# A change to a kernel

A Trainium2 kernel in Tile. Each change is traced through the code before it is run; then its result is given, and at the end why.

## The reference

~~~python
import math
import jax, jax.numpy as jnp
from jax import lax
import numpy as np
D_MODEL = 1024
BATCH = 1
SEQ = 256
DEPTH = 2
N_META = 16
N_MIXERS = 2
POOL_WINDOWS = (2, 4, 8, 16)
N_POOL_GROUPS = len(POOL_WINDOWS)
POOL_GROUP = D_MODEL // N_POOL_GROUPS
DIFF_HEAD_DIM = 64
DIFF_HEADS = D_MODEL // (2 * DIFF_HEAD_DIM)
D_FF = 256 * ((8 * D_MODEL // 3 + 255) // 256)
Q_BLOCK = 128
EPS = 1e-6
N_POOL_LAYERS = (DEPTH + 1) // 2
N_ATTN_LAYERS = DEPTH // 2
kernel_name = 'hybrid_pool_diffattn_macaron'
def rmsnorm(x, g):
    xf = x.astype(jnp.float32)
    y = xf * lax.rsqrt(jnp.mean(xf * xf, axis=-1, keepdims=True) + EPS)
    return (y * g.astype(jnp.float32)).astype(x.dtype)
def swiglu(h, w1, w3, w2):
    return (jax.nn.silu(h @ w1) * (h @ w3)) @ w2
def lambda_init_fn(layer_idx):
    return 0.8 - 0.6 * math.exp(-0.3 * layer_idx)
def causal_multiscale_pool(h, w, b, scale):
    bsz, L, D = h.shape
    hf = h.astype(jnp.float32)
    cs = jnp.pad(jnp.cumsum(hf, axis=1), ((0, 0), (1, 0), (0, 0)))
    hg = hf.reshape(bsz, L, N_POOL_GROUPS, POOL_GROUP)
    csg = cs.reshape(bsz, L + 1, N_POOL_GROUPS, POOL_GROUP)
    t = jnp.arange(L)
    pooled = []
    for g, win in enumerate(POOL_WINDOWS):
        lo = jnp.maximum(t + 1 - win, 0)
        cnt = (t + 1 - lo).astype(jnp.float32)
        pooled.append((csg[:, 1:, g] - csg[:, lo, g]) / cnt[None, :, None])
    pooled = jnp.stack(pooled, axis=2)
    diff = (pooled - hg).astype(h.dtype)
    y = jnp.einsum('blgc,gcd->blgd', diff, w) + b
    return y.reshape(bsz, L, D) * scale
def diff_attention(h, w_qkv, w_o, lq1, lk1, lq2, lk2, subln_g, lambda_init):
    bsz, L, D = h.shape
    H, d = DIFF_HEADS, DIFF_HEAD_DIM
    q, k, v = jnp.split(h @ w_qkv, 3, axis=-1)
    q = q.reshape(bsz, L, H, 2, d)
    k = k.reshape(bsz, L, H, 2, d)
    v = v.reshape(bsz, L, H, 2 * d)
    lam = (jnp.exp(jnp.sum(lq1.astype(jnp.float32) * lk1.astype(jnp.float32)))
           - jnp.exp(jnp.sum(lq2.astype(jnp.float32) * lk2.astype(jnp.float32)))
           + lambda_init)
    n_blk = -(-L // Q_BLOCK)
    Lp = n_blk * Q_BLOCK
    qb = jnp.pad(q, ((0, 0), (0, Lp - L), (0, 0), (0, 0), (0, 0)))
    qb = qb.reshape(bsz, n_blk, Q_BLOCK, H, 2, d).transpose(1, 0, 2, 3, 4, 5)
    key_pos = jnp.arange(L)
    neg = jnp.finfo(jnp.float32).min
    def block(args):
        qi, i = args
        s = jnp.einsum('bqhcd,bkhcd->bhcqk', qi, k).astype(jnp.float32) * (d ** -0.5)
        qpos = i * Q_BLOCK + jnp.arange(Q_BLOCK)
        mask = key_pos[None, :] <= qpos[:, None]
        p = jax.nn.softmax(jnp.where(mask, s, neg), axis=-1)
        a = p[:, :, 0] - lam * p[:, :, 1]
        return jnp.einsum('bhqk,bkhe->bqhe', a.astype(v.dtype), v)
    o = lax.map(block, (qb, jnp.arange(n_blk)))
    o = o.transpose(1, 0, 2, 3, 4).reshape(bsz, Lp, H, 2 * d)[:, :L]
    o = rmsnorm(o, subln_g) * (1.0 - lambda_init)
    return o.reshape(bsz, L, H * 2 * d) @ w_o
def setup_inputs(seed: int = 0) -> dict:
    key = jax.random.key(seed)
    ks = jax.random.split(key, 20)
    f32 = jnp.float32
    nrm = lambda k, s, sc: jax.random.normal(k, s, f32) * sc
    gain = lambda k, s: 1.0 + 0.02 * jax.random.normal(k, s, f32)
    NP, NA = N_POOL_LAYERS, N_ATTN_LAYERS
    return {
        'x': jax.random.normal(ks[0], (BATCH, SEQ, D_MODEL), f32),
        'meta_tokens': nrm(ks[1], (N_META, D_MODEL), 1.0),
        'ffn_norm_pre': gain(ks[2], (DEPTH, 2, D_MODEL)),
        'ffn_norm_post': gain(ks[3], (DEPTH, 2, D_MODEL)),
        'ffn_w1': nrm(ks[4], (DEPTH, 2, D_MODEL, D_FF), D_MODEL ** -0.5),
        'ffn_w3': nrm(ks[5], (DEPTH, 2, D_MODEL, D_FF), D_MODEL ** -0.5),
        'ffn_w2': nrm(ks[6], (DEPTH, 2, D_FF, D_MODEL), D_FF ** -0.5),
        'mix_norm_pre': gain(ks[7], (DEPTH, D_MODEL)),
        'mix_norm_post': gain(ks[8], (DEPTH, D_MODEL)),
        'pool_w': nrm(ks[9], (NP, N_POOL_GROUPS, POOL_GROUP, POOL_GROUP), POOL_GROUP ** -0.5),
        'pool_b': nrm(ks[10], (NP, N_POOL_GROUPS, POOL_GROUP), 0.01),
        'pool_scale': 1.0 + 0.1 * jax.random.normal(ks[11], (NP, D_MODEL), f32),
        'attn_w_qkv': nrm(ks[12], (NA, D_MODEL, 3 * D_MODEL), D_MODEL ** -0.5),
        'attn_w_o': nrm(ks[13], (NA, D_MODEL, D_MODEL), D_MODEL ** -0.5),
        'attn_lambda_q1': nrm(ks[14], (NA, DIFF_HEAD_DIM), 0.1),
        'attn_lambda_k1': nrm(ks[15], (NA, DIFF_HEAD_DIM), 0.1),
        'attn_lambda_q2': nrm(ks[16], (NA, DIFF_HEAD_DIM), 0.1),
        'attn_lambda_k2': nrm(ks[17], (NA, DIFF_HEAD_DIM), 0.1),
        'attn_subln': gain(ks[18], (NA, 2 * DIFF_HEAD_DIM)),
    }
def reference(x, meta_tokens, ffn_norm_pre, ffn_norm_post, ffn_w1, ffn_w3, ffn_w2,
              mix_norm_pre, mix_norm_post, pool_w, pool_b, pool_scale,
              attn_w_qkv, attn_w_o, attn_lambda_q1, attn_lambda_k1, attn_lambda_q2,
              attn_lambda_k2, attn_subln):
    bsz = x.shape[0]
    meta = jnp.broadcast_to(meta_tokens[None].astype(x.dtype), (bsz, N_META, x.shape[-1]))
    h = jnp.concatenate([meta, x], axis=1)
    for i in range(DEPTH):
        f = swiglu(rmsnorm(h, ffn_norm_pre[i, 0]), ffn_w1[i, 0], ffn_w3[i, 0], ffn_w2[i, 0])
        h = h + 0.5 * rmsnorm(f, ffn_norm_post[i, 0])
        hn = rmsnorm(h, mix_norm_pre[i])
        j = i // N_MIXERS
        if i % N_MIXERS == 0:
            m = causal_multiscale_pool(hn, pool_w[j], pool_b[j], pool_scale[j])
        else:
            m = diff_attention(hn, attn_w_qkv[j], attn_w_o[j], attn_lambda_q1[j],
                               attn_lambda_k1[j], attn_lambda_q2[j], attn_lambda_k2[j],
                               attn_subln[j], lambda_init_fn(i))
        h = h + rmsnorm(m, mix_norm_post[i])
        f = swiglu(rmsnorm(h, ffn_norm_pre[i, 1]), ffn_w1[i, 1], ffn_w3[i, 1], ffn_w2[i, 1])
        h = h + 0.5 * rmsnorm(f, ffn_norm_post[i, 1])
    return h[:, N_META:]
_drawn_inputs = setup_inputs
def setup_inputs(seed=0):
    import zlib
    import numpy as np
    out = dict(_drawn_inputs(seed))
    spreads = {}
    factors = {'ffn_norm_post': 3.119,
     'attn_lambda_q1': 200.0,
     'attn_subln': 200.0,
     'mix_norm_pre': 3.01,
     'mix_norm_post': 3.499}
    for name, (base, spread) in spreads.items():
        noise = np.random.default_rng([zlib.crc32(name.encode()), seed]).standard_normal(out[name].shape)
        drawn = base * np.exp(spread * noise) if base else spread * noise
        out[name] = __import__('jax').numpy.asarray(drawn.astype(out[name].dtype))
    for name, factor in factors.items():
        out[name] = (out[name] * factor).astype(out[name].dtype)
    return out
~~~

## The kernel

This version passes the check below. Parts that the changes do not touch are left out, as marked.

~~~python
import math
from contextlib import ExitStack
import concourse.bass as bass
import concourse.tile as tile
from concourse import mybir
from concourse._compat import with_exitstack
from concourse.masks import make_identity
F32 = mybir.dt.float32
F32R = mybir.dt.float32r
AF = mybir.ActivationFunctionType
ALU = mybir.AluOpType
ENG = mybir.EngineType
PSUM = bass.MemoryType.PSUM
P = 128
D = 1024
NK = D // P
NMETA = 16
SEQ = 256
L = NMETA + SEQ
FF = 2816
NB = FF // P
H = 8
HD = 64
EPS = 1e-6
WINDOWS = (2, 4, 8, 16)
NEG = -3.0e38
LAMBDA_INIT = 0.8 - 0.6 * math.exp(-0.3)
UNIT = 1024
W2_CUT = (8, 7, 7)
# ... lines 30 to 47 stand in the diff
        src, n = self.units[u][:2]
        self.raws[u] = self.raw_pool.tile([P, UNIT], F32, tag="raw", name="raw")
# ... lines 50 to 56 stand in the diff
        if u == len(self.units):
            return
# ... lines 59 to 64 stand in the diff
        hi = self.pool.tile([P, UNIT], F32R, tag="whi", name="whi", bufs=WT_BUFS + 1)
        self.nc.scalar.copy(out=hi[:, :n], in_=self.raws[u][:, :n])
        self.parts[u] = [hi, None]
    def split(self, count=1):
        for _ in range(count):
            u = self.done
            if u == len(self.units):
                return
            while self.highs <= min(u + 1, len(self.units) - 1):
# ... lines 74 to 79 stand in the diff
            hi = self.parts[u][0]
            self.nc.vector.tensor_tensor(lo[:, :n], raw[:, :n], hi[:, :n].bitcast(F32), ALU.subtract)
# ... lines 82 to 94 stand in the diff
def trunk(ctx, tc, ht, w13a, w13b, w2t, w2n, wqkva, wqkv, wo, wp, vec, lamv, mask, band, fix, gpost, out):
    nc = tc.nc
    ctx.enter_context(tc.manual_schedule(engines={ENG.PE, ENG.Activation, ENG.DVE, ENG.SP}))
    const = ctx.enter_context(tc.tile_pool(name="const", bufs=1))
    act = ctx.enter_context(tc.tile_pool(name="act", bufs=1))
    raw_pool = ctx.enter_context(tc.tile_pool(name="raw", bufs=RAW_BUFS))
    wt = ctx.enter_context(tc.tile_pool(name="wt", bufs=WT_BUFS))
    tmp = ctx.enter_context(tc.tile_pool(name="tmp", bufs=2))
    units = []
    early = ExitStack()
    bands = early.enter_context(tc.tile_pool(name="bands", bufs=1, side="right")).tile([P, 4, 672], F32R, name="bands")
    def up_units(i, b):
        return [(w13b[i, b - 3, c], 1024) for c in range(2)]
    def ffn_units(i):
        units.extend((w13a[i, k], 768) for k in range(NK))
        for b in range(3, NB):
            units.extend(up_units(i, b))
            if i == 0 and b % 4 == 0 and b < 20:
                units.append((band[:, b // 4 - 1], 672, bands[:, b // 4 - 1]))
        for j in range(NK):
            at = 0
            for m in W2_CUT:
# ... lines 117 to 123 stand in the diff
    units.extend((wqkv[hh, c], 1024) for hh in range(H - 2) for c in range(3))
    units.extend((wo[j], 1024) for j in range(NK))
    units.extend((w13a[3, k], 768) for k in range(NK))
    for b in range(3, NB):
        units.extend(up_units(3, b))
        units.append((w2n[b - 3], 1024))
    units.extend((w2n[b], 1024) for b in range(NB - 3, NB))
    w = Weights(nc, raw_pool, wt, units)
    h = [act.tile([P, L], F32, name=f"h{j}", tag=f"h{j}") for j in range(NK)]
    vt = const.tile([P, C_ALL], F32, name="vt")
    nc.scalar.dma_start(out=vt, in_=vec)
    for j in range(NK):
        nc.sync.dma_start(out=h[j], in_=ht[:, j, :])
        w.load_ahead(j + 1)
    ones = const.tile([P, P], F32, name="ones")
    nc.gpsimd.memset(ones, -0.5 / D)
    ones_e = const.tile([P, P], F32, name="ones_e")
    nc.gpsimd.memset(ones_e, -0.5 / P)
    eps_c = const.tile([P, 1], F32, name="eps_c")
    nc.gpsimd.memset(eps_c, EPS)
    zero_c = const.tile([P, 1], F32, name="zero_c")
    nc.gpsimd.memset(zero_c, 0.0)
    ident = const.tile([P, P], F32, name="ident")
    make_identity(nc, ident)
    dummy = const.tile([P, 1], F32, name="dummy")
    nc.scalar.activation(out=dummy, in_=eps_c, func=AF.Abs_reciprocal_sqrt)
    half = const.tile([P, 32], F32, name="half")
# ... lines 151 to 156 stand in the diff
    def mm3(out_ap, a, b, start, stop):
        nc.tensor.matmul(out_ap, lhsT=a[0], rhs=b[0], start=start, stop=False)
        nc.tensor.matmul(out_ap, lhsT=a[1], rhs=b[0], start=False, stop=False)
        nc.tensor.matmul(out_ap, lhsT=a[0], rhs=b[1], start=False, stop=stop)
    def wcol(parts, c, n=P):
        return parts[0][:, c:c + n], parts[1][:, c:c + n]
    def xcol(x, lo, hi):
        return x[0][:, lo:hi], x[1][:, lo:hi]
    def warm(bank, operand, count, n=256):
        idle = bank()
        for _ in range(count):
            nc.tensor.matmul(idle[:, :n], lhsT=operand[:, 0:P], rhs=operand[:, 0:n], start=True, stop=True)
    def newton(out, y, s, n, off):
        t = tmp.tile([P, L], F32, tag="nt", name="nt", bufs=1)[:, :n]
        nc.vector.tensor_tensor(t, y, y, ALU.mult)
        nc.vector.scalar_tensor_tensor(t, s, off, t, ALU.add, ALU.mult)
        nc.vector.scalar_tensor_tensor(out, t, 1.5, y, ALU.add, ALU.mult)
    def rsqrt_table(s, n, eps, tag, width=L):
        y = tmp.tile([P, width], F32, tag=f"ny{tag}", name="ny", bufs=1)[:, :n]
        nc.scalar.activation(out=y, in_=s, func=AF.Abs_reciprocal_sqrt, scale=-2.0, bias=eps_c if eps else zero_c)
        return y
    def rsqrt(s, n, eps, tag, width=L, ahead=None):
        y = rsqrt_table(s, n, eps, tag, width)
        if ahead is not None:
            table(ahead, y[:, 0:1])
        newton(y, y, s, n, -0.5 * EPS if eps else 0.0)
        return y
# ... lines 184 to 193 stand in the diff
            n = self.n
            for j, (a, b) in enumerate(self.post.ab):
                t = tmp.tile([P, L], F32, tag="rt", name="rt")
                nc.vector.tensor_tensor(t[:, :n], b[:, :n], self.post.y, ALU.mult)
# ... lines 198 to 241 stand in the diff
            nc.scalar.mul(out=hi, in_=h[j], mul=g)
# ... lines 243 to 253 stand in the diff
            self.sq = [None] * NK
# ... lines 255 to 271 stand in the diff
            n = self.n
            sq = tmp.tile([P, L], F32, tag="sq", name="sq", bufs=3)
            nc.scalar.activation(out=sq[:, :n], in_=y, func=AF.Square, scale=scale, bias=bias)
            self.sq[j] = sq
            if add and j < NK - 1:
                self.add(j)
        def add(self, j):
            n, sq = self.n, self.sq[j]
            if self.acc is None:
                self.acc = sq
            else:
                acc = tmp.tile([P, L], F32, tag="pacc", name="pacc")
                nc.vector.tensor_tensor(acc[:, :n], self.acc[:, :n], sq[:, :n], ALU.add)
                self.acc = acc
        def rms(self, bank, eps):
            n = self.n
            s = bank()
            nc.tensor.matmul(s[:, :n], lhsT=ones, rhs=self.acc[:, :n], start=True, stop=False)
            nc.tensor.matmul(s[:, :n], lhsT=ones, rhs=self.sq[NK - 1][:, :n], start=False, stop=True)
            self.s, self.off = s[:, :n], -0.5 * EPS if eps else 0.0
            self.y = rsqrt_table(self.s, n, eps, "r1")
# ... lines 293 to 299 stand in the diff
                for q, n in enumerate(spans):
                    nc.tensor.matmul(us[q][:, :n], lhsT=parts[k][a][:, q * P:(q + 1) * P], rhs=x[:, :n],
                                     start=start, stop=stop)
                start = False
        res.begin()
        ahead = sum(x is not None for x in res.hi)
# ... lines 306 to 322 stand in the diff
            self.parts = {}
        def scale(self, u1):
            a = tmp.tile([P, L], F32, tag="ua", name="ua", bufs=3)
            nc.vector.tensor_tensor(a[:, :self.n], u1[:, :self.n], self.r2[:, :self.n], ALU.mult)
            return a
        def silu(self, a):
# ... lines 329 to 331 left out
        def product(self, b, s, u3):
            n, name = self.n, f"{b}" if self.per_block else ""
            bufs = 1 if self.per_block else 5
            nc.vector.tensor_tensor(s[:, :n], u3[:, :n], s[:, :n], ALU.mult)
            hi = self.pool.tile([P, n], F32R, tag="ghi" + name, name="ghi", bufs=bufs)
            lo = self.pool.tile([P, n], F32R, tag="glo" + name, name="glo", bufs=bufs)
            nc.scalar.copy(out=hi, in_=s[:, :n])
            self.parts[b] = (hi, lo)
            self.left = (lo, s, hi)
        def low(self):
            lo, s, hi = self.left
            nc.vector.tensor_tensor(lo, s[:, :self.n], hi.bitcast(F32), ALU.subtract)
        def group(self, us):
            ss = [self.silu(self.scale(us[2 * b])) for b in range(3)]
            left = []
            for b in range(3):
                self.product(b, ss[b], us[2 * b + 1])
                left.append(self.left)
            w.refill(1)
            for self.left in left:
                self.low()
            w.refill(1)
    def ffn(i, res, ps, post):
        n = L
        def bank():
            return ps.tile([P, 512], F32, tag="bank", name="bank")
        with tc.tile_pool(name=f"ffn{i}", bufs=1, reuse_waits="tile") as gp:
# ... lines 359 to 365 stand in the diff
            gate = Gate(n, r2, gp, True)
            gate.group(us)
            for b in range(3, NB):
                u1, u3 = bank(), bank()
                for c, u in enumerate((u1, u3)):
                    parts = w.take()
                    for k in range(NK):
                        mm3(u[:, :n], wcol(parts, k * P), res.x[k], k == 0, k == NK - 1)
                    if c == 0:
                        s = gate.silu(gate.scale(u1))
                        w.refill(2)
                    else:
                        gate.product(b, s, u3)
                        w.refill(1)
                        gate.low()
            table(AF.Abs_reciprocal_sqrt, gate.s[:, 0:1])
            for j in range(NK):
                y = bank()
                b = 0
                for q, m in enumerate(W2_CUT):
                    parts = w.take()
                    for o in range(m):
                        mm3(y[:, :n], wcol(parts, o * P), gate.parts[b], b == 0, b == NB - 1)
                        b += 1
                    if j < NK - 1 or q == 0:
                        w.refill(2)
                post.squared(j, y[:, :n])
                if j < NK - 1:
                    post.scaled(j, y[:, :n])
                    post.first(j)
            post.rms(bank, False)
            post.scaled(NK - 1, y[:, :n])
    def pool_mix(res, ps, post):
        def bank():
            return ps.tile([P, 512], F32, tag="bank", name="bank")
        tok = ((0, P), (P, 2 * P), (2 * P, L))
        rows = (P, P, NMETA)
        z = [[bank() for _ in rows] for _ in range(2)]
# ... lines 404 to 464 stand in the diff
        lam_t, lp, ls = lam
        def bank():
            return bank_of[0]()
        o_parts = [None] * H
        st = {}
        def evac_q(hh, q):
            qf = ap.tile([P, SEQ], F32, tag="qf", name="qf", bufs=3)
            nc.vector.tensor_tensor(qf, q[:, :SEQ], st["r2"][:, :SEQ], ALU.mult)
            st[hh] = {"q": qf}
        def evac_k(hh, k):
            kf = ap.tile([P, L], F32, tag="kf", name="kf", bufs=3)
            nc.vector.tensor_tensor(kf[:, NMETA:], k[:, :SEQ], st["r2"][:, :SEQ], ALU.mult)
            nc.vector.tensor_tensor(kf[:, :NMETA], k[:, SEQ:L], st["r2"][:, SEQ:L], ALU.mult)
# ... lines 478 to 482 left out
        def scores(hh):
            qf, kf = st[hh]["q"], st[hh]["k"]
            out_s = []
            for c in range(2):
                rows = slice(c * HD, (c + 1) * HD)
                b = bank()
                nc.tensor.matmul(b[:, 0:144], lhsT=qf[rows, :P], rhs=kf[rows, :144], start=True, stop=True)
# ... lines 490 to 521 left out
        def softmax_mix(hh):
            es, sm = st[hh]["es"][0], st[hh]["sm"]
            nc.vector.reciprocal(sm, sm)
            at = []
# ... lines 526 to 532 left out
        def atrans(hh):
# ... lines 534 to 540 left out
            at = ap.tile([P, 3 * P], F32, tag="at", name="at")
# ... lines 542 to 545 left out
        def mix(hh):
            vh = st[hh]["vh"]
            at, am = st[hh]["at"]
# ... lines 549 to 552 left out
            sq = ap.tile([P, SEQ], F32, tag="osq", name="osq")
            nc.scalar.activation(out=sq, in_=o[:, :SEQ], func=AF.Square)
            st[hh]["o"] = (o, sq)
        def norm(hh):
            n = SEQ
            o, sq = st[hh]["o"]
            s = bank()
            nc.tensor.matmul(s[:, :n], lhsT=ones_e, rhs=sq, start=True, stop=True)
            y = ap.tile([P, SEQ], F32, tag="oy", name="oy")
            nc.scalar.activation(out=y, in_=s[:, :n], func=AF.Ln, scale=-2.0, bias=eps_c)
            nc.scalar.activation(out=y, in_=y, func=AF.Exp, scale=-0.5)
            st[hh]["n"] = (s, y)
        def scale_o(hh):
            n = SEQ
# ... lines 567 to 569 left out
            of = ap.tile([P, SEQ], F32, tag="of", name="of")
            nc.vector.scalar_tensor_tensor(of, o[:, :SEQ], subg, y, ALU.mult, ALU.mult)
            hi = ap.tile([P, SEQ], F32R, tag=f"ohi{hh}", name="ohi", bufs=1)
            lo = ap.tile([P, SEQ], F32R, tag=f"olo{hh}", name="olo", bufs=1)
            nc.scalar.copy(out=hi, in_=of)
            nc.vector.tensor_tensor(lo, of, hi.bitcast(F32), ALU.subtract)
            o_parts[hh] = (hi, lo)
        us = [bank() for _ in range(6)]
        spans = [SEQ, L, L] * 2
        s2 = bank()
        nc.vector.memset(s2[:, 300:303], 0.0)
        def sums():
            nc.tensor.matmul(s2[:, :L], lhsT=ones, rhs=res.acc, start=True, stop=True)
# ... lines 583 to 589 stand in the diff
        nc.vector.tensor_tensor(lp, lam_t[:, 0::2, :], lam_t[:, 1::2, :], ALU.mult)
        nc.vector.tensor_reduce(ls, lp, mybir.AxisListType.X, ALU.add)
        nc.scalar.activation(out=ls, in_=ls, func=AF.Exp)
        nc.vector.tensor_tensor(nlam, ls[:, 1:2], ls[:, 0:1], ALU.subtract)
        nc.vector.tensor_scalar(nlam, nlam, -LAMBDA_INIT, None, ALU.add)
        for hh in range(2):
            evac_q(hh, us[3 * hh])
            evac_k(hh, us[3 * hh + 1])
            evac_v(hh, us[3 * hh + 2])
        def project(c):
            n = SEQ if c == 0 else L
            b = bank()
            parts = w.take()
            for k in range(NK):
                mm3(b[:, :n], wcol(parts, k * P), xcol(res.x[k], 0, n), k == 0, k == NK - 1)
            return b
        evac_q(2, project(0))
        w.refill(1)
# ... lines 608 to 617 left out
        w.refill(1)
# ... lines 619 to 622 left out
        w.refill(2)
# ... lines 624 to 626 left out
        ready = ()
        for hh in range(3, H):
            q = project(0)
            for m in ready:
                scale_o(m)
            evac_q(hh, q)
# ... lines 633 to 641 stand in the diff
            w.refill(2)
            evac_v(hh, project(2))
            for m in ready:
                mix(m)
            sb = scores(hh)
            vtrans(hh)
# ... lines 648 to 653 left out
        softmax_mix(H - 1)
        return o_parts, (atrans, mix, norm, scale_o)
    def attn_out(o_parts, steps, pu, py, post, bank_of):
        atrans, mix, norm, scale_o = steps
        bank_of[0] = lambda: pu.tile([P, 512], F32, tag="u", name="u")
        n = SEQ
        ys, parts = [], []
        for j in range(4):
            ys.append(py.tile([P, 512], F32, tag="y", name="y"))
            parts.append(w.take())
        def heads(j, lo, hi):
            for hh in range(lo, hi):
                mm3(ys[j][:, :n], wcol(parts[j], hh * P), o_parts[hh], hh == 0, hh == H - 1)
# ... lines 667 to 678 left out
        for lo in (5, 6):
            for j in range(4):
                heads(j, lo, lo + 1)
        w.refill(2, held=4)
        for j in range(NK):
            if j >= 4:
                ys.append(py.tile([P, 512], F32, tag="y", name="y"))
                parts.append(w.take())
                heads(j, 0, 7)
            heads(j, 7, 8)
            post.squared(j, ys[j][:, :n])
            if j < NK - 1:
                post.scaled(j, ys[j][:, :n])
                post.first(j)
                w.refill(1, held=max(0, 3 - j))
            if j == 5:
                table(AF.Abs_reciprocal_sqrt, post.bt[5][:, 0:1])
        post.rms(bank_of[0], True)
        post.scaled(NK - 1, ys[NK - 1][:, :n])
    def last_ffn(res, fp, pu, py):
        n = SEQ
# ... lines 700 to 703 left out
        gp = fp.tile([P, D], F32, name="gp")
        nc.sync.dma_start(out=gp, in_=gpost)
        us = [ubank() for _ in range(4)] + [ybank() for _ in range(2)]
        s2 = ybank()
        def sums():
            nc.tensor.matmul(s2[:, :n], lhsT=ones, rhs=res.acc[:, :n], start=True, stop=True)
# ... lines 710 to 716 stand in the diff
        gate = Gate(n, r2, fp, False)
        gate.group(us)
        gs = gate.parts
        hn = [fp.tile([P, D], F32, name=f"hn{t}", tag=f"hn{t}") for t in range(2)]
        def down(b):
            parts = w.take()
            g = gs.pop(b)
            for t in range(2):
                for d in range(2):
                    mm3(ys[t][d], xcol(g, t * P, (t + 1) * P), wcol(parts, d * 512, 512), b == 0, b == NB - 1)
        for b in range(3, NB):
            u1, u3 = ybank() if b == 3 else ubank(), ubank()
            for c, u in enumerate((u1, u3)):
                parts = w.take()
                for k in range(NK):
                    mm3(u[:, :n], wcol(parts, k * P), xcol(res.x[k], 0, n), k == 0, k == NK - 1)
                if c == 0:
                    s = gate.silu(gate.scale(u1))
                    w.refill(2)
                else:
                    gate.product(b, s, u3)
                    w.refill(1)
                    gate.low()
            if b == 3:
                ys = [[ybank(), ybank()] for _ in range(2)]
# ... lines 742 to 750 left out
        last = [(w.take(), gs.pop(b)) for b in range(NB - 3, NB)]
        for t in range(2):
# ... lines 753 to 755 left out
            o = fp.tile([P, D], F32, tag="o", name="o", bufs=2)
            for d in range(2):
                y = ys[t][d]
                for q, (parts, g) in enumerate(last):
                    mm3(y, xcol(g, t * P, (t + 1) * P), wcol(parts, d * 512, 512), False, q == 2)
                nc.scalar.activation(out=junk, in_=y, func=AF.Square, scale=1.0 / 32.0, accum_out=ms[:, d:d + 1])
                if d == 0:
                    part = fp.tile([P, 1], F32, tag="part", name="part", bufs=2)
                    nc.vector.tensor_tensor(part, ms[:, 0:1], epsb[:, t:t + 1], ALU.add)
                else:
# ... lines 766 to 768 left out
                    nc.scalar.activation(out=r, in_=ms[:, 1:2], func=AF.Abs_reciprocal_sqrt, bias=part)
                    nc.vector.tensor_scalar(v, ms[:, 1:2], part, -0.5, ALU.add, ALU.mult)
                c = slice(d * 512, (d + 1) * 512)
                nc.vector.scalar_tensor_tensor(yg[:, c], y, 0.5, gp[:, c], ALU.mult, ALU.mult)
            nc.vector.scalar_tensor_tensor(q, r, r, v, ALU.mult, ALU.mult)
            nc.vector.scalar_tensor_tensor(r, q, 1.5, r, ALU.add, ALU.mult)
            for q, (c0, c1) in enumerate(((0, 512), (512, 768), (768, 1024))):
                nc.vector.scalar_tensor_tensor(o[:, c0:c1], yg[:, c0:c1], r, hn[t][:, c0:c1], ALU.mult, ALU.add)
                (nc.scalar if t and q == 1 else nc.sync).dma_start(out=out[t, :, c0:c1], in_=o[:, c0:c1])
    nc.vector.tensor_scalar(half, vt[:, C_FPOST:C_FPOST + 32], 0.5, None, ALU.mult)
# ... lines 779 to 802 stand in the diff
        nc.sync.dma_start(out=mask_t, in_=mask)
        lam_t = ap.tile([P, 4, HD], F32, name="lam_t", bufs=1)
        nc.sync.dma_start(out=lam_t, in_=lamv)
        lp = ap.tile([P, 2, HD], F32, name="lp", bufs=1)
        ls = ap.tile([P, 2], F32, name="ls", bufs=1)
        nlam = ap.tile([P, 1], F32, name="nlam", bufs=1)
        bank_of = [lambda: ps.tile([P, 512], F32, tag="bank", name="bank")]
        o_parts, steps = attention(res, ap, mask_t, nlam, (lam_t, lp, ls), bank_of)
    with tc.tile_pool(name="pu", bufs=4, space=PSUM, reuse_waits="tile") as pu, \
            tc.tile_pool(name="py", bufs=4, space=PSUM, reuse_waits="tile") as py:
        attn_out(o_parts, steps, pu, py, post, bank_of)
        late.close()
        with tc.tile_pool(name="ffn3", bufs=1, reuse_waits="tile") as fp:
            last_ffn(Residual(post, C_FPRE + 24), fp, pu, py)
# ... lines 817 to 857 left out
def kernel(**inputs):
# ... lines 859 to 865 left out
    for name, a in laid.items():
        arrays[f"in_{name}"] = a
        args.append(nc.dram_tensor(f"in_{name}", a.shape, mybir.dt.from_np(a.dtype), kind="ExternalInput").ap())
    args.append(nc.dram_tensor("out_0", (2, P, D), F32, kind="ExternalOutput").ap())
# ... lines 870 to 874 left out
~~~

## The check

Each version is built for the chip and then run in the instruction-level simulator with its race detector on. The run must end, and the outputs must be finite and agree with the reference within bounds. A version can fail by a data race, a semaphore race, a deadlock, NaN or inf, wrong values, a read of memory that it has not written, or a refusal by the build. The simulator fills memory that was never written with NaN and refuses most reads of bytes that still belong to an earlier tile. Tile gives a tile its slot at its first write; tiles of one tag take their slots in the order in which the code first writes them, while other ready work may be reordered; a deadlock over slots is found when the kernel is built. The race detector takes semaphore waits and drains, with what follows from them, as order. Queue order serves between TensorE's matmuls and transposes, except in the row-tile case below; on another engine it does not order a compute instruction's write after an earlier compute instruction's read, whatever the distance. It also counts as data races, when nothing orders them, two engines on one PSUM bank and 32-partition quadrant, reads included; two matmuls from different row tiles of one tiling mode into one bank and quadrant; and two Pool instructions in which different Q7 cores both read or both write the same 16 partitions, the cores being counted from each operand's start partition. A wait on an engine's compute instruction covers its earlier compute instructions. Most reads of SBUF or PSUM bytes last written under another tensor's name are refused, padding included.

## Change 1, to the kernel above

~~~diff
--- before.py
+++ after.py
@@ -30,18 +30,25 @@
 RAW_BUFS = 6
 WT_BUFS = 8
 SLACK = 1
-EARLY = 3
-AHEAD = 1
-WARM = 3
-ROT = 0
-REFILL_POOL = (6, 7)
+LATE = 2
+AHEAD = (0, 1, 1, 1, 1)
+ORDER = [(0, 1, 2, 3, 4, 5, 6, 7)] * 5
+WARM = 8
+WARM0 = 16
+WARM2 = 0
+WARM3 = 0
+EARLY = 4
+VEC = (1, 2, 3, 4, 5)
+MACT = 1
+EVAC = ((0, 0, 256), (0, 256, 512), (1, 0, 512))
+REFILL_POOL = ()
 REFILL = [[0, 0, 0, 0, 1, 1, 2, 2]] * 5
 C_FPRE, C_FPOST, C_MPRE, C_MPOST, C_PB, C_PS, C_SUB = 0, 32, 64, 80, 96, 104, 112
 C_ALL = 113
 class Weights:
     def __init__(self, nc, raw_pool, pool, units):
         self.nc, self.raw_pool, self.pool, self.units = nc, raw_pool, pool, units
-        self.raws, self.parts = {}, {}
+        self.raws, self.parts, self.whole = {}, {}, []
         self.loaded = self.highs = self.done = self.used = 0
     def _load(self):
         u = self.loaded
@@ -50,7 +57,8 @@
         self.nc.sync.dma_start(out=self.raws[u][:, :n], in_=src)
         self.loaded += 1
     def load_ahead(self, upto=10 ** 9):
-        while self.loaded < min(len(self.units), self.done + RAW_BUFS, upto):
+        first = min(self.whole + [self.done])
+        while self.loaded < min(len(self.units), first + RAW_BUFS, upto):
             self._load()
     def _high(self):
         u = self.highs
@@ -59,6 +67,8 @@
         self.load_ahead()
         n = self.units[u][1]
         self.highs += 1
+        if self.units[u][2:] == (None,):
+            return
         if len(self.units[u]) > 2:
             self.nc.scalar.copy(out=self.units[u][2], in_=self.raws[u][:, :n])
             return
@@ -74,6 +84,9 @@
                 self._high()
             raw, n = self.raws.pop(u), self.units[u][1]
             self.done += 1
+            if self.units[u][2:] == (None,):
+                self.whole.append(u)
+                self.parts[u] = raw
             if len(self.units[u]) > 2:
                 continue
             lo = self.pool.tile([P, UNIT], F32R, tag="wlo", name="wlo")
@@ -82,13 +95,16 @@
             self.parts[u][1] = lo
             self.load_ahead()
     def take(self):
-        while len(self.units[self.used]) > 2:
+        while len(self.units[self.used]) > 2 and self.units[self.used][2] is not None:
             self.used += 1
         u = self.used
         while self.done <= u:
             self.split()
         self.used += 1
         return self.parts.pop(u)
+    def release(self):
+        self.whole = []
+        self.load_ahead()
     def refill(self, limit=1, held=0):
         self.split(max(0, min(limit, self.used - held + WT_BUFS - SLACK - self.done)))
 @with_exitstack
@@ -117,7 +133,7 @@
                 units.append((w2t[i, j, :, at * P:(at + m) * P], m * P))
                 at += m
     ffn_units(0)
-    units.extend((wp[u], 1024) for u in range(2))
+    units.extend((wp[u], 1024, None) for u in range(2))
     ffn_units(1)
     ffn_units(2)
     units.extend((wqkva[k], 768) for k in range(NK))
@@ -151,6 +167,7 @@
     pbs = const.tile([P, NK], F32, name="pbs")
     psg = const.tile([P, NK], F32, name="psg")
     subg = const.tile([P, 1], F32, name="subg")
+    pfirst = const.tile([P, 2 * NK], F32, name="pfirst")
     pbg = const.tile([P, NK], F32, name="pbg")
     fix_t = const.tile([P, 4, NMETA], F32, name="fix_t")
     nc.gpsimd.dma_start(out=fix_t, in_=fix)
@@ -184,10 +201,11 @@
     def table(func, src):
         nc.scalar.activation(out=dummy, in_=src, func=func)
     class Residual:
-        def __init__(self, post, gcol):
-            self.post, self.g = post, gcol
+        def __init__(self, post, gcol, whole=False):
+            self.post, self.g, self.whole = post, gcol, whole
+            self.t = self.sq = None
             self.n = post.n if post else L
-            self.sq = [None] * NK
+            self.acc = None
             self.x = [None] * NK
             self.hi = [None] * NK
         def begin(self):
@@ -198,44 +216,47 @@
                 self.hi[j] = act.tile([P, L], F32R, tag=f"xhi{j}", name="xhi")
                 nc.vector.tensor_tensor(self.hi[j][:, :n], a[:, :n], t[:, :n], ALU.add)
             self.post.refine()
-            self.product(0)
         def product(self, j):
             n = self.n
             t = tmp.tile([P, L], F32, tag="rt", name="rt")
             nc.vector.tensor_tensor(t[:, :n], self.post.bt[j][:, :n], self.post.r[:, :n], ALU.mult)
             self.t = t
-        def tile(self, j):
+        def tile(self, j, after=None):
+            if self.t is None:
+                self.product(j)
             n, g = self.n, vt[:, self.g + j:self.g + j + 1]
             hj = h[j][:, :n]
             nc.vector.tensor_tensor(hj, hj, self.t[:, :n], ALU.add)
             hi = self.hi[j]
             if hi is None:
-                hi = act.tile([P, L], F32R, tag=f"xhi{j}", name="xhi")
+                hi = act.tile([P, L], F32 if self.whole else F32R, tag=f"xhi{j}", name="xhi")
                 nc.scalar.mul(out=hi[:, :n], in_=hj, mul=g)
             sq = tmp.tile([P, L], F32, tag="rsq", name="rsq", bufs=3)
             nc.scalar.activation(out=sq[:, :n], in_=hj, func=AF.Square)
-            self.sq[j] = sq
-            if j < NK - 1:
-                self.product(j + 1)
-            if j:
-                self.square(j - 1)
-            lo = act.tile([P, L], F32R, tag=f"xlo{j}", name="xlo")
-            nc.vector.scalar_tensor_tensor(lo[:, :n], hj, g, hi[:, :n].bitcast(F32), ALU.mult, ALU.subtract)
-            if j == NK - 1:
-                self.square(j)
+            self.t = None
+            if after is not None:
+                self.product(after)
+            self.flush()
+            self.sq = sq
+            lo = None
+            if not self.whole:
+                lo = act.tile([P, L], F32R, tag=f"xlo{j}", name="xlo")
+                nc.vector.scalar_tensor_tensor(lo[:, :n], hj, g, hi[:, :n].bitcast(F32), ALU.mult, ALU.subtract)
+            if after is None:
+                self.flush()
             self.x[j] = (hi, lo)
-        def square(self, j):
-            n = self.n
-            if j == 0:
+        def flush(self):
+            n, sq, self.sq = self.n, self.sq, None
+            if self.acc is None or sq is None:
+                self.acc = sq
                 return
             acc = tmp.tile([P, L], F32, tag="acc", name="acc")
-            prev = self.sq[0] if j == 1 else self.acc
-            nc.vector.tensor_tensor(acc[:, :n], prev[:, :n], self.sq[j][:, :n], ALU.add)
+            nc.vector.tensor_tensor(acc[:, :n], self.acc[:, :n], sq[:, :n], ALU.add)
             self.acc = acc
     class Start(Residual):
         def begin(self):
             pass
-        def tile(self, j):
+        def tile(self, j, after=None):
             hi = act.tile([P, L], F32R, tag=f"xhi{j}", name="xhi")
             lo = act.tile([P, L], F32R, tag=f"xlo{j}", name="xlo")
             g = vt[:, self.g + j:self.g + j + 1]
@@ -243,11 +264,11 @@
             nc.vector.scalar_tensor_tensor(lo, h[j], g, hi.bitcast(F32), ALU.mult, ALU.subtract)
             sq = tmp.tile([P, L], F32, tag="rsq", name="rsq", bufs=3)
             nc.scalar.activation(out=sq, in_=h[j], func=AF.Square)
-            self.sq[j] = sq
+            self.sq = sq
             self.x[j] = (hi, lo)
-            self.square(j)
+            self.flush()
     class Post:
-        def __init__(self, n, gains, next_gain, ahead=AHEAD):
+        def __init__(self, n, gains, next_gain, ahead):
             self.n, self.gains, self.next, self.ahead, self.acc = n, gains, next_gain, ahead, None
             self.ab = []
             self.bt = [None] * NK
@@ -255,17 +276,27 @@
         def first(self, j):
             if j >= self.ahead:
                 return
-            n, g = self.n, vt[:, self.next + j:self.next + j + 1]
+            self.old(j)
+            n = self.n
+            b = act.tile([P, L], F32, tag=f"xhi{j}", name="b")
+            nc.scalar.mul(out=b[:, :n], in_=self.bt[j][:, :n], mul=vt[:, self.next + j:self.next + j + 1])
+            self.ab[j][1] = b
+        def old(self, j):
+            n = self.n
             a = act.tile([P, L], F32, tag=f"xlo{j}", name="a")
+            nc.scalar.mul(out=a[:, :n], in_=h[j][:, :n], mul=vt[:, self.next + j:self.next + j + 1])
+            self.ab.append([a, None])
+        def new(self, j, y, gain, bias):
             b = act.tile([P, L], F32, tag=f"xhi{j}", name="b")
-            nc.scalar.mul(out=a[:, :n], in_=h[j][:, :n], mul=g)
-            nc.scalar.mul(out=b[:, :n], in_=self.bt[j][:, :n], mul=g)
-            self.ab.append((a, b))
-        def scaled(self, j, y, bias=None):
+            nc.scalar.activation(out=b[:, :self.n], in_=y, func=AF.Identity, scale=gain, bias=bias)
+            self.ab[j][1] = b
+        def scaled(self, j, y, bias=None, vector=False):
             self.bt[j] = act.tile([P, L], F32, tag=f"bt{j}", name="bt")
             o, g = self.bt[j][:, :self.n], self.gains[:, j:j + 1]
             if bias is None:
                 nc.scalar.mul(out=o, in_=y, mul=g)
+            elif vector:
+                nc.vector.tensor_scalar(o, y, g, bias, ALU.mult, ALU.add)
             else:
                 nc.scalar.activation(out=o, in_=y, func=AF.Identity, scale=g, bias=bias)
         def squared(self, j, y, scale=1.0, bias=0.0, add=True):
@@ -293,7 +324,7 @@
         def refine(self):
             self.r = tmp.tile([P, L], F32, tag="r1", name="r1", bufs=1)
             newton(self.r[:, :self.n], self.y, self.s, self.n, self.off)
-    def first_blocks(res, us, spans, sums, refill):
+    def first_blocks(res, us, spans, sums, refill, order):
         parts = {}
         def go(k, pairs, start=False, stop=False):
             for a, x in pairs:
@@ -306,17 +337,21 @@
         for k in range(ahead):
             parts[k] = w.take()
             go(k, [(0, res.hi[k]), (1, res.hi[k])], start=k == 0)
-        for k in range(NK):
-            res.tile(k)
+        for i, k in enumerate(order):
+            last = i == NK - 1
+            res.tile(k, None if last else order[i + 1])
             hi, lo = res.x[k]
             if k >= ahead:
                 parts[k] = w.take()
                 go(k, [(0, hi)], start=k == 0)
-                if k == NK - 1:
+                if last:
                     sums()
                 go(k, [(1, hi)])
-            go(k, [(0, lo)], stop=k == NK - 1)
-            w.refill(refill[k])
+            elif last:
+                sums()
+            go(k, [(0, lo)], stop=last)
+            left = [t for t in range(ahead) if t not in order[:i + 1]]
+            w.refill(refill[i], held=len(parts) - left[0] if left else 0)
     class Gate:
         def __init__(self, n, r2, pool, per_block):
             self.n, self.r2, self.pool, self.per_block = n, r2, pool, per_block
@@ -359,7 +394,7 @@
             us = [bank() for _ in range(6)]
             s2 = bank()
             first_blocks(res, us, [n] * 6,
-                         lambda: nc.tensor.matmul(s2[:, :n], lhsT=ones, rhs=res.acc, start=True, stop=True), REFILL[i])
+                         lambda: nc.tensor.matmul(s2[:, :n], lhsT=ones, rhs=res.acc, start=True, stop=True), REFILL[i], ORDER[i])
             r2 = rsqrt(s2[:, :n], n, True, "r2", ahead=AF.Silu)
             post.acc = tmp.tile([P, L], F32, tag="pacc", name="pacc")
             nc.vector.tensor_scalar(post.acc, s2[:, :n], -0.5 * EPS, -2.0 * EPS * D / P, ALU.add, ALU.mult)
@@ -404,61 +439,69 @@
         sums = bank()[:, 0:3]
         idle = bank()
         nc.vector.memset(sums, 0.0)
+        warm(lambda: idle, bands[:, 0], WARM0)
         res.begin()
         def inner(g, kc):
             for ti, m in enumerate(rows):
-                x = xcol(res.x[2 * g + kc], *tok[ti])
-                mm3(z[g // 2][ti][:m, (g % 2) * 256:(g % 2 + 1) * 256], x,
-                    wcol(parts, ((g % 2) * 2 + kc) * 256, 256), kc == 0, kc == 1)
+                nc.tensor.matmul(z[g // 2][ti][:m, (g % 2) * 256:(g % 2 + 1) * 256],
+                                 lhsT=res.x[2 * g + kc][0][:, tok[ti][0]:tok[ti][1]],
+                                 rhs=wraw[:, ((g % 2) * 2 + kc) * 256:((g % 2) * 2 + kc + 1) * 256],
+                                 start=kc == 0, stop=kc == 1)
         for j in range(NK):
-            res.tile(j)
+            res.tile(j, j + 1 if j < NK - 1 else None)
             if j % 4 == 0:
-                parts = w.take()
-            inner(j // 2, 0) if j % 2 == 0 else None
-            if j == NK - 1:
-                for ti, m in enumerate(rows):
-                    nc.tensor.matmul(sums[:m, ti:ti + 1], lhsT=res.acc[:, tok[ti][0]:tok[ti][1]], rhs=ones[:, 0:1],
-                                     start=True, stop=True)
-            inner(j // 2, 1) if j % 2 else None
-            warm(lambda: idle, parts[0], WARM)
+                wraw = w.take()
+            if j < NK - LATE:
+                inner(j // 2, j % 2)
+        for ti, m in enumerate(rows):
+            nc.tensor.matmul(sums[:m, ti:ti + 1], lhsT=res.acc[:, tok[ti][0]:tok[ti][1]], rhs=ones[:, 0:1],
+                             start=True, stop=True)
+        for j in range(post.ahead):
+            post.old(j)
+        for j in range(NK - LATE, NK):
+            inner(j // 2, j % 2)
         r2 = rsqrt(sums, 3, True, "rc", 3)
-        warm(lambda: idle, parts[0], 24)
+        warm(lambda: idle, bands[:, 0], WARM)
+        w.release()
         with tc.tile_pool(name="poolw", bufs=1, reuse_waits="tile") as pw:
-            zs = []
-            for q in range(2):
-                row = []
-                for ti, m in enumerate(rows):
-                    zhi = pw.tile([P, 512], F32R, tag=f"zhi{q}{ti}", name="zhi")
-                    zlo = pw.tile([P, 512], F32R, tag=f"zlo{q}{ti}", name="zlo")
-                    nc.scalar.mul(out=zhi[:m], in_=z[q][ti][:m], mul=r2[:m, ti:ti + 1])
-                    nc.vector.scalar_tensor_tensor(zlo[:m], z[q][ti][:m], r2[:m, ti:ti + 1], zhi[:m].bitcast(F32),
-                                                   ALU.mult, ALU.subtract)
-                    row.append((zhi, zlo))
-                zs.append(row)
+            zs = [[pw.tile([P, D], F32R, tag=f"zhi{ti}", name="zhi"), pw.tile([P, D], F32R, tag=f"zlo{ti}", name="zlo")]
+                  for ti in range(2)]
+            zm = pw.tile([P, D], F32, tag="zm", name="zm")
+            for q, c0, c1 in EVAC:
+                at = slice(q * 512 + c0, q * 512 + c1)
+                for ti in range(2):
+                    hi, lo = zs[ti]
+                    nc.scalar.mul(out=hi[:, at], in_=z[q][ti][:, c0:c1], mul=r2[:, ti:ti + 1])
+                    nc.vector.scalar_tensor_tensor(lo[:, at], z[q][ti][:, c0:c1], r2[:, ti:ti + 1],
+                                                   hi[:, at].bitcast(F32), ALU.mult, ALU.subtract)
+                (nc.scalar if MACT else nc.vector).mul(out=zm[:NMETA, at], in_=z[q][2][:NMETA, c0:c1], mul=r2[:NMETA, 2:3]) if MACT else nc.vector.tensor_scalar(zm[:NMETA, at], z[q][2][:NMETA, c0:c1], r2[:NMETA, 2:3], None, ALU.mult)
             ys = []
             for j in range(NK):
                 y = bank()
                 ys.append(y)
                 g = j // 2
-                c = (j % 4) * P
-                for ti, m in enumerate(rows):
-                    at, n = ((P, L), (0, SEQ), (400, L))[ti]
+                c = slice(j * P, (j + 1) * P)
+                for ti in range(2):
+                    at, n = ((P, L), (0, SEQ))[ti]
                     for part in range(2):
-                        nc.tensor.matmul(y[:, :n], lhsT=zs[j // 4][ti][part][:m, c:c + P], rhs=bands[:m, g, at:at + n],
-                                         start=ti == 0 and part == 0, stop=ti == 2 and part == 1)
+                        nc.tensor.matmul(y[:, :n], lhsT=zs[ti][part][:, c], rhs=bands[:, g, at:at + n],
+                                         start=ti == 0 and part == 0, stop=False)
+                nc.tensor.matmul(y[:, :L], lhsT=zm[:NMETA, c], rhs=bands[:NMETA, g, 400:400 + L].bitcast(F32),
+                                 start=False, stop=True)
                 nc.vector.tensor_tensor(y[:, SEQ:L], y[:, SEQ:L], fix_t[:, g, :], ALU.mult)
                 post.squared(j, y[:, :L], vt[:, C_PS + j:C_PS + j + 1], pbs[:, j:j + 1], add=False)
                 if j:
                     post.add(j - 1)
-                if j < EARLY:
-                    post.scaled(j, y[:, :L], pbg[:, j:j + 1])
-                if j < EARLY:
-                    post.first(j)
+                if 0 < j <= EARLY:
+                    post.scaled(j - 1, ys[j - 1][:, :L], pbg[:, j - 1:j], j in VEC)
                 if j in REFILL_POOL:
                     w.refill(1)
-            warm(bank, zs[0][0][0], 36)
-            post.rms(bank, True)
-            warm(bank, zs[0][0][0], 16)
+            for j in range(post.ahead):
+                post.new(j, ys[j][:, :L], pfirst[:, j:j + 1], pfirst[:, NK + j:NK + j + 1])
+            s = bank()
+            warm(lambda: s, zs[0][0], WARM2)
+            post.rms(lambda: s, True)
+            warm(lambda: s, zs[0][0], WARM3)
             for j in range(EARLY, NK):
                 post.scaled(j, ys[j][:, :L], pbg[:, j:j + 1])
     def attention(res, ap, mask_t, nlam, lam, bank_of):
@@ -583,7 +626,7 @@
             for ti, m in enumerate((P, P, NMETA)):
                 nc.tensor.matmul(s2[:m, 300 + ti:301 + ti], lhsT=res.acc[:, ti * P:ti * P + m], rhs=ones[:, 0:1],
                                  start=True, stop=True)
-        first_blocks(res, us, spans, sums, REFILL[3])
+        first_blocks(res, us, spans, sums, REFILL[3], ORDER[3])
         st["r2"] = rsqrt(s2[:, :L], L, True, "r2")
         st["rc"] = rsqrt(s2[:, 300:303], 3, True, "rc", 3)
         nc.scalar.preload_act_table_set("natural_log_exp_and_others")
@@ -633,9 +676,6 @@
             w.refill(1)
             softmax_mix(hh - 1)
             evac_k(hh, project(1))
-            if hh == H - 1:
-                for _ in range(ROT):
-                    bank()
             ready = mixed[hh]
             for m in ready:
                 atrans(m)
@@ -710,7 +750,7 @@
             for t in range(2):
                 nc.tensor.matmul(s2[:, 300 + t:301 + t], lhsT=res.acc[:, t * P:(t + 1) * P], rhs=ones[:, 0:1],
                                  start=True, stop=True)
-        first_blocks(res, us, [n] * 6, sums, REFILL[4])
+        first_blocks(res, us, [n] * 6, sums, REFILL[4], ORDER[4])
         r2 = rsqrt(s2[:, :n], n, True, "r2", ahead=AF.Silu)
         epsb = fp.tile([P, 2], F32, name="epsb")
         nc.vector.tensor_scalar(epsb, s2[:, 300:302], -0.5 * EPS, -2.0 * EPS, ALU.add, ALU.mult)
@@ -779,24 +819,26 @@
     mp0, mp1 = C_MPOST, C_MPOST + NK
     with tc.tile_pool(name="ps", bufs=8, space=PSUM) as ps:
         warm(lambda: ps.tile([P, 512], F32, tag="bank", name="bank"), ones, 11, P)
-        post = Post(L, half[:, 0:8], C_MPRE, 0)
+        post = Post(L, half[:, 0:8], C_MPRE, AHEAD[0])
         ffn(0, Start(None, C_FPRE), ps, post)
         nc.vector.tensor_tensor(pbs, vt[:, C_PB:C_PB + NK], vt[:, C_PS:C_PS + NK], ALU.mult)
         nc.vector.tensor_tensor(psg, vt[:, C_PS:C_PS + NK], vt[:, mp0:mp1], ALU.mult)
         nc.vector.tensor_tensor(pbg, pbs, vt[:, mp0:mp1], ALU.mult)
+        nc.vector.tensor_tensor(pfirst[:, :NK], psg, vt[:, C_FPRE + 8:C_FPRE + 16], ALU.mult)
+        nc.vector.tensor_tensor(pfirst[:, NK:], pbg, vt[:, C_FPRE + 8:C_FPRE + 16], ALU.mult)
         nc.vector.tensor_scalar(subg, vt[:, C_SUB:C_SUB + 1], 1.0 - LAMBDA_INIT, None, ALU.mult)
-        res = Residual(post, C_MPRE)
-        post = Post(L, psg, C_FPRE + 8)
+        res = Residual(post, C_MPRE, whole=True)
+        post = Post(L, psg, C_FPRE + 8, AHEAD[1])
         pool_mix(res, ps, post)
         early.close()
         res = Residual(post, C_FPRE + 8)
-        post = Post(L, half[:, 8:16], C_FPRE + 16)
+        post = Post(L, half[:, 8:16], C_FPRE + 16, AHEAD[2])
         ffn(1, res, ps, post)
         res = Residual(post, C_FPRE + 16)
-        post = Post(L, half[:, 16:24], C_MPRE + 8)
+        post = Post(L, half[:, 16:24], C_MPRE + 8, AHEAD[3])
         ffn(2, res, ps, post)
         res = Residual(post, C_MPRE + 8)
-        post = Post(SEQ, vt[:, mp1:mp1 + NK], C_FPRE + 24)
+        post = Post(SEQ, vt[:, mp1:mp1 + NK], C_FPRE + 24, AHEAD[4])
         late = ExitStack()
         ap = late.enter_context(tc.tile_pool(name="attn", bufs=2, reuse_waits="tile"))
         mask_t = ap.tile([P, L], F32, name="mask_t", bufs=1)
~~~

### Trace

1. The diff, hunk by hunk.
- Constants: `AHEAD` becomes a tuple, `ORDER` is the identity, `REFILL_POOL` is empty, `EARLY` is 4.
- `Weights`: units marked `None` stay as raw fp32 (tag "raw", 6 slots), recorded in `whole`; `release` is added.
- The two `wp` units are marked `None`; `pfirst` is added to const.
- `Residual`: a `whole` mode without lo, `product` called through `after`, `flush` in place of `square`.
- `Post`: `old`, `new` and a vector form of `scaled`.
- `first_blocks`: `order`, and a `held` count.
- `pool_mix`: fp32 inner matmuls, new z tiles, `zm`, changed bank order.
- `ROT` goes; callers pass `AHEAD[...]`, and `pfirst` is computed.

2. Can `self.raws[u]` be missing? Let wp be U and U+1. In the last w2 round (j=7), q=0 takes U-3, so `used` is U-2. `refill(2)` permits `done` up to U-2+8-1 = U+5. The last such split is u=U+4, which needs `_high` of U+5. `load_ahead` has first=U and loads while `loaded < U+6`, so raw U+5 exists. Units U..U+5 fill exactly six raw slots. The next split would need U+6, but no refill runs until `w.release()`, and takes of U and U+1 find `done` already past them. If `done` were lower, `take` would split only as far as U+1. It closes with nothing to spare.

3. After `release`, first=U+5 and loads go to U+10. Live raws are U+5..U+10, six. Slots of U and U+1 need the `inner` matmuls finished; all of them stand before `release` in the code, so the SP waits only on earlier PE work. `take` skips band units (`is not None`) but not the wp units, and pops `parts[u] = raw`. `_high` returns before allocating whi for them, and `split` continues before wlo. ffn1 then takes U+2, already split. No cycle.

4. Does `flush` lose a square? Tile 0: acc None, sq None, so acc stays None, then sq=sq0. Tile 1: acc=sq0. Tile 2: acc=sq0+sq1. Tile 7 adds sq6, sets sq7, and as `after` is None flushes sq7. All eight are summed. rsq has 3 slots: at tile 2 sq0, sq1, sq2 live; the flush frees two before tile 3. `Start.tile` flushes at once and accumulates likewise. A None sq with a non-None acc never arises.

5. In whole mode there is no lo, so does a wait disappear that guarded "rt" (2 slots)? `product(j+2)` overwrites the t that the add of tile j read, both on DVE, where queue order does not serve. Between them, the add of tile j+1 reads t(j+1), written by `product(j+1)`; that same-engine read-after-write needs a semaphore wait, as the Trainium skill's Vector page warns. `product(j+1)` comes after the add of tile j, so a wait on it covers that read.

6. PSUM banks. First writes go sums, idle (`WARM0`), then z00, z01, z02, z10, z11, z12: eight tiles. ffn0's norm bank `s` is still needed by `refine` in `res.begin()`. It is the newest of the old eight, so z12, first written at j=4, receives it, after `begin`. Then y0 takes sums (read by `rsqrt`), y1 idle (last warm before), y2..y7 the z banks, all evacuated earlier in the code. The ninth, `s = bank()`, takes y1's bank; y1's last read is `scaled(1)` at j=2, before `rms`. `scaled` covers 0..3 in the loop (0<j<=4) and 4..7 afterwards, from y4..y7, still held. No deadlock.

7. Accumulation flags. Each z bank holds two column groups. The start for an odd g clears the bank's bits, but the even g has run kc=0 and 1 already, j being in order with 6 and 7 late. The PSUM page says the clear leaves data alone. In y: start on ti=0 over 272 columns, then ti=1 over 256, then the K=16 matmul over 272 with stop. All columns were first covered by ti=0.

8. Operands. `inner` multiplies fp32 `res.x[..][0]` by fp32 `wraw`, columns to (1*2+1)*256+256=1024. The meta matmul has `zm` F32 against `bands[...].bitcast(F32)`, 400..672, the row end. Only 16 rows of `zm` are written and 16 read. `EVAC` covers q=0 0..512 and q=1 0..512, so 1024 columns of zhi, zlo and zm. `warm` reads `bands[:, 0]`, copied by the b=4 unit in ffn0. `zs[0][0]` is used with count 0. `zlo` takes only one PSUM tensor input. Vector `scaled` has two fp32 pointer scalars, which the DVE page allows.

9. `old(0)` writes xlo0 from h[0] after its update; ffn0's reads of xlo0 are over. `new(0)` writes xhi0 after the inner reads, with scale psg*g and bias pbg*g; this equals the former b = bt*g. `pfirst` is written before `pool_mix`. `begin` unpacks the two-item list as before. bt tiles are overwritten after `product` has read every old one.

10. `first_blocks`: order identity, ahead 0 or 1. At i=0 with ahead 1, `left` is empty and held is 0. For k=7, k>=ahead, so `sums` runs after the final flush, and the lo product carries stop. Space: poolw is 5 tiles of 4 KiB instead of 12 of 2 KiB; `pfirst` adds 64 bytes.

11. Forecast: no fault was met. The riskiest access is the raw tile held for PE; `first = min(self.whole + [self.done])` with the refill bound U+5 closes it. What remains open is builder detail in unseen lines.

Verdict before the run: it passes the check (chance of passing: 83 in 100).

### Result

The version passed the check.

## Why change 1 passed

A near version gave wrong values:

~~~text
output 0 (1, 256, 1024): relative error 7.093e-02 (under 2e-2 is asked for); farthest at (0, 172, 594): -4.678781509399414 for -1.5463736057281494
~~~

From that version to this one:

~~~diff
--- before.py
+++ after.py
@@ -237,5 +237,5 @@
             if after is not None:
                 self.product(after)
-                self.flush()
+            self.flush()
             self.sq = sq
             lo = None
~~~

The riskiest place is the running sum of squares in `Residual`. `tile` holds one pending square in `self.sq`, and `flush` adds it to `self.acc` one tile later. Tile 7 is called with `after` None. The unconditional `self.flush()` before `self.sq = sq` adds sq6 there, and `if after is None: self.flush()` adds sq7, so all eight squares reach `sums`.

The near version puts that `flush` under `if after is not None`. Tiles 0 to 6 behave the same, but at tile 7 `self.sq = sq` overwrites sq6 before it was added. `res.acc` then holds seven of eight 128-row blocks. That affects all five `Residual` objects (`Start` overrides `tile`). If blocks carry similar energy, the reciprocal root is high by about sqrt(8/7), roughly 7%. The reported 7.093e-02 is compatible with that, though its propagation was not run. No memory rule is broken, so the message is finite wrong values.

The deciding rule comes from the code: a deferred term must be consumed before its holder is reassigned. Before the change, `square(j - 1)` under `if j:` plus `square(j)` at the last tile protected it. The other tight spot, six raw slots, is kept by `first = min(self.whole + [self.done])` and the bound in `refill`, with no refill in `pool_mix` before `w.release()`.

On a chip. No chip run of this version is shown, and a pass in the simulator leaves that open.

The trace in hindsight. The forecast was right. Step 4 decided it: it runs tiles 0, 1, 2 and 7 and states "Tile 7 adds sq6, sets sq7", exactly the action the near version loses. Recounted and holding: step 2's units U to U+5 in six slots, step 3's loads to U+10, step 8's 1024 and 672 columns, step 10's five tiles of 4 KiB against twelve of 2 KiB. Step 11 named the raw slots as riskiest; they are a real risk, but the near run shows the pending square. The pass settles, for the simulator only, the open builder doubt of step 11 and the bank rotation of step 6, whose slot order is partly inferred.

To carry over. When a change defers an accumulation by one loop trip through a single holder, run the last trip by hand and check that the previous pending term is added before the holder is reassigned, as well as the final one after it.
